# A change to a kernel

A Trainium2 kernel in Tile. Each change is traced through the code before it is run; then its result is given, and at the end why.

## The inputs

From the reference program:

~~~python
D_MODEL = 1024
BATCH = 1
SEQ = 1024
DEPTH = 1
DEC_BATCH = 1
DEC_SEQ = 32
PAST_LEN = 512
CHUNK = 64
Q_BLOCK = 128
H_A = 8
NOPE = 64
ROPE = 32
DV = 64
Q_RANK = 384
KV_RANK = 256
ROPE_BASE = 10000.0
H_B = 8
D_HB = 64
D_FF = 2816
CONV_W = 3
EPS = 1e-6
NEG = -1e30
MLA_SCALE = (NOPE + ROPE) ** -0.5
SB_SCALE = D_HB ** -0.5
IN_SPLITS = [int(v) for v in np.cumsum([Q_RANK, KV_RANK, ROPE, H_B * D_HB, H_B * D_HB, H_B * D_HB, D_MODEL])]
N_IN = Q_RANK + KV_RANK + ROPE + 3 * H_B * D_HB + 2 * D_MODEL
kernel_name = "mla_stickbreaking_gated_hybrid_streaming_step"
_drawn_inputs = setup_inputs
def setup_inputs(seed: int = 0) -> dict:
    key = jax.random.key(seed)
    ks = iter(jax.random.split(key, 40))
    nrm = lambda shape, s=1.0: jax.random.normal(next(ks), shape, jnp.float32) * s
    gain = lambda n: 1.0 + nrm((DEPTH, n), 0.05)
    L = DEPTH
    return {
        "x_prompt": nrm((BATCH, SEQ, D_MODEL)),
        "x_sample": nrm((DEC_BATCH, DEC_SEQ, D_MODEL)),
        "cache_mla_ckv": nrm((L, DEC_BATCH, PAST_LEN, KV_RANK)),
        "cache_mla_krope": nrm((L, DEC_BATCH, PAST_LEN, ROPE)),
        "cache_sb_k": nrm((L, DEC_BATCH, PAST_LEN, H_B, D_HB)),
        "cache_sb_v": nrm((L, DEC_BATCH, PAST_LEN, H_B, D_HB)),
        "state_ffn_conv": nrm((L, DEC_BATCH, CONV_W - 1, 2 * D_FF)),
        "c_prompt": nrm((BATCH, D_MODEL)),
        "c_sample": nrm((DEC_BATCH, D_MODEL)),
        "w_ada": nrm((L, D_MODEL, 6 * D_MODEL), D_MODEL ** -0.5),
        "b_ada": nrm((L, 6 * D_MODEL), 0.01),
        "g_pre_mix": gain(D_MODEL),
        "g_post_mix": gain(D_MODEL),
        "g_pre_ffn": gain(D_MODEL),
        "g_post_ffn": gain(D_MODEL),
        "w_in": nrm((L, D_MODEL, N_IN), D_MODEL ** -0.5),
        "g_q_lat": gain(Q_RANK),
        "w_uq": nrm((L, Q_RANK, H_A * (NOPE + ROPE)), Q_RANK ** -0.5),
        "g_kv_lat": gain(KV_RANK),
        "w_uk": nrm((L, KV_RANK, H_A * NOPE), KV_RANK ** -0.5),
        "w_uv": nrm((L, KV_RANK, H_A * DV), KV_RANK ** -0.5),
        "w_proj_a": nrm((L, H_A * DV, D_MODEL), (H_A * DV) ** -0.5),
        "w_proj_b": nrm((L, H_B * D_HB, D_MODEL), (H_B * D_HB) ** -0.5),
        "w_out": nrm((L, D_MODEL, D_MODEL), D_MODEL ** -0.5),
        "w_up": nrm((L, D_MODEL, 2 * D_FF), D_MODEL ** -0.5),
        "conv_w": nrm((L, CONV_W, 2 * D_FF), CONV_W ** -0.5),
        "conv_b": nrm((L, 2 * D_FF), 0.01),
        "w_down": nrm((L, D_FF, D_MODEL), D_FF ** -0.5),
    }
def setup_inputs(seed=0):
    import zlib
    import numpy as np
    out = dict(_drawn_inputs(seed))
    spreads = {}
    factors = {'cache_mla_krope': 2.693, 'b_ada': 3.413, 'g_q_lat': 8.0, 'conv_b': 8.0}
    for name, (base, spread) in spreads.items():
        noise = np.random.default_rng([zlib.crc32(name.encode()), seed]).standard_normal(out[name].shape)
        drawn = base * np.exp(spread * noise) if base else spread * noise
        out[name] = __import__('jax').numpy.asarray(drawn.astype(out[name].dtype))
    for name, factor in factors.items():
        out[name] = (out[name] * factor).astype(out[name].dtype)
    return out
~~~

## The kernel

This version passes the check below. Parts that the changes do not touch are left out, as marked.

~~~python
import numpy as np
from contextlib import ExitStack
import concourse.bass as bass
import concourse.tile as tile
from concourse import mybir
F32 = mybir.dt.float32
F32R = mybir.dt.float32r
BF16 = mybir.dt.bfloat16
AF = mybir.ActivationFunctionType
ALU = mybir.AluOpType
AX = mybir.AxisListType
PSUM = bass.MemoryType.PSUM
DRAM = bass.MemoryType.DRAM
P = 128
D = 1024
KT = 8
TP = 1024
TS = 32
T = TP + TS
NB = 352
PAST = 512
KS = PAST + TS
NH = 8
FF = 2816
NCH = FF // P
EPS = 1e-6
NEG = -1e30
N_IN = 4256
BIG = 1056
# ... lines 30 to 35 stand in the diff
        self.n = 0
        self.in_w = []
    def nm(self, s):
        self.n += 1
        return f"{s}_{self.n}"
    BUFS = {"A": 5, "Q": 3, "big": 3, "o": 2, "QZ": 1, "t": 5, "mh": 3, "ml": 3, "ada": 1, "G": 1, "Gs": 1, "xs": 1, "jk": 1, "s": 3, "pv": 1, "tr": 2, "mm": 2, "KSm": 1, "VSm": 1, "ObH": 1, "ObL": 1}
    def tl(self, pool, shape, dt=F32, tag=None):
        return pool.tile(shape, dt, tag=tag, name=self.nm(tag or "t"), bufs=self.BUFS.get(tag))
    def bank(self, tag):
        return self.tl(self.ps, [P, 512], F32, tag)
    def hi(self, out, in_, scale=1.0):
        self.nc.scalar.activation(out, in_, AF.Identity, scale=scale)
    def lo(self, out, full, hi):
        self.nc.vector.tensor_tensor(out, full, hi.bitcast(F32), ALU.subtract)
    def mm3(self, ps, lh, ll, rh, rl, start, stop):
        m = self.nc.tensor.matmul
        m(ps, lh, rh, start=start, stop=False)
        m(ps, lh, rl, start=False, stop=False)
        m(ps, ll, rh, start=False, stop=stop)
    def wload(self, parts):
        nc = self.nc
        raw = self.tl(self.W, [P, 1024], F32, "wr")
        for c0, n, src, k in parts:
            nc.sync.dma_start(raw[:, c0 : c0 + n].rearrange("p (k c) -> p k c", k=k), src)
        return raw
    def wsplit(self, raw, n=1024):
        h = self.tl(self.W, [P, 1024], F32R, "wh")
        l = self.tl(self.W, [P, 1024], F32R, "wl")
        self.hi(h[:, :n], raw[:, :n])
        self.lo(l[:, :n], raw[:, :n], h[:, :n])
        return h, l
    def rstd(self, ss, n, rows):
        nc = self.nc
        v = self.tl(self.sm, [P, 1], F32, "rv")
        r = self.tl(self.sm, [P, 1], F32, "rs")
        nc.gpsimd.tensor_scalar(v[:rows], ss[:rows], 1.0 / n, EPS, ALU.mult, ALU.add)
        nc.gpsimd.tensor_tensor(r[:rows], v[:rows], self.mhalf[:rows], ALU.pow)
        return r
    def sumsq(self, src, rows, pool, tag, width=1024):
        junk = self.tl(pool, [P, width], F32, tag)
        junk = (junk.bitcast(BF16) if width == 512 else junk)[:, : src.shape[-1]]
        ss = self.tl(self.sm, [P, 1], F32, "ss")
        self.nc.scalar.activation(junk[:rows], src, AF.Square, accum_out=ss[:rows])
        return ss
    def consts(self):
        nc, a = self.nc, self.a
        nc.scalar.preload_act_table_set("natural_log_exp_and_others")
        c = self.cp = self.ctx.enter_context(self.tc.tile_pool(name="const", bufs=1))
        self.sm = self.ctx.enter_context(self.tc.tile_pool(name="small", bufs=4))
        self.ps = self.ctx.enter_context(self.tc.tile_pool(name="ps", bufs=2, space=PSUM))
        self.dr = self.ctx.enter_context(self.tc.tile_pool(name="scratch", bufs=1, space=DRAM))
        self.W = self.ctx.enter_context(self.tc.tile_pool(name="w", bufs=2))
        def ct(shape, dt=F32, name="c"):
            return c.tile(shape, dt, name=self.nm(name))
        self.idt = ct([P, P])
        nc.sync.dma_start(self.idt, a["k_ident"])
        self.idb = ct([P, P], BF16)
        nc.vector.tensor_copy(self.idb, self.idt)
# ... lines 94 to 100 left out
        self.sel = ct([P, P])
        nc.sync.dma_start(self.sel, a["k_sel"])
# ... lines 103 to 106 left out
        self.cvT = ct([P, 6, 44])
        self.adaT = ct([P, 6, 8, 2])
        self.g1 = ct([P, 8, 2])
        self.g2 = ct([P, 8, 2])
        self.CV = ct([P, 4, 44])
    def rows_T(self, ps, v, srcs, dma):
        for r0, n, x in srcs:
            dma(v[r0 : r0 + n], x.rearrange("(k p) -> k p", p=P))
        n = v.shape[0]
        self.nc.tensor.transpose(ps[:, :n], v, self.idt[:n, :n])
        return ps[:, :n]
    def late_vectors(self):
        nc, a = self.nc, self.a
        v = self.tl(self.At, [P, TP], F32, "A")
        ps = self.bank("tr")
# ... lines 122 to 128 left out
    def ada_prep(self, tp):
# ... lines 130 to 139 left out
        nc.scalar.activation(sg, cr, AF.Exp, scale=-1.0)
# ... lines 141 to 143 left out
        ps = self.bank("tr")
# ... lines 145 to 148 left out
        self.gtd = self.dr.tile([2, 2, D], F32, name="gtd")
# ... lines 150 to 180 left out
    def gain(self, out, v, g0, k0=0, n=8):
# ... lines 182 to 188 left out
        ps = self.bank("s")
# ... lines 190 to 197 left out
        tr = self.bank("s")
# ... lines 199 to 206 left out
    def norm_T(self, t0, xs, g, sv, tp, k0=0, k1=KT):
        nc = self.nc
        if t0 < 8:
# ... lines 210 to 212 left out
            for k in range(k0, k1, m):
                tr = self.bank("tr")
                f = self.tl(tp, [P, 512], F32, "hf").rearrange("p (k c) -> p k c", k=m)
                for e in range(m):
                    kc = slice((k + e) * P, (k + e) * P + P)
# ... lines 218 to 220 left out
                for e in range(m):
                    nc.scalar.activation(f[:, e], tr[:, e * n : e * n + n], AF.Identity,
                                         bias=self.adaT[:, sv, k + e, 0:1], scale=g[:, k + e, 0:1])
# ... lines 224 to 238 left out
    def quarters(self, dst, src, eng=None):
        for j in range(4):
            c = slice(j * 256, j * 256 + 256)
            if eng is None:
                self.nc.sync.dma_start(dst[32 * j : 32 * j + 32], src[:, c])
            else:
                eng.dma_start(dst[:, c], src[32 * j : 32 * j + 32])
    def rstd_s(self, f, tp):
        nc = self.nc
        junk = self.tl(tp, [P, 512], F32, "hf")[:, :256]
        ss = self.tl(self.sm, [P, 1], F32, "ss")
        nc.scalar.activation(junk, f, AF.Square, accum_out=ss)
        ps = self.bank("tr")
        nc.tensor.matmul(ps[:, 0:1], self.sel, ss, start=True, stop=True)
        tot = self.tl(self.sm, [P, 1], F32, "tot")
        nc.vector.tensor_copy(tot, ps[:, 0:1])
        return self.rstd(tot, D, P)
    def new_H(self):
        self.Hp = self.tc.alloc_tile_pool(name=self.nm("H"), bufs=1, side="right", reuse_waits="tile")
        self.Hht = self.Hp.tile([P, KT, T], F32R, name=self.nm("hh"))
        self.Hlt = self.Hp.tile([P, KT, T], F32R, name=self.nm("hl"))
        self.Hh = [self.Hht[:, k] for k in range(KT)]
        self.Hl = [self.Hlt[:, k] for k in range(KT)]
    def stage_h(self):
# ... lines 263 to 265 left out
        with self.tc.tile_pool(name="st_h", bufs=2, reuse_waits="tile") as tp, self.tc.tile_pool(name="wada", bufs=8, reuse_waits="tile") as wp:
            self.ada_prep(tp)
            xts = []
            def load(t):
                x = self.tl(wp, [P, D], F32, "x")
                nc.sync.dma_start(x, a["x_prompt"][0, t * P : (t + 1) * P])
                nc.vector.tensor_scalar(x, x, self.rstd(self.sumsq(x, P, tp, "jk0", 1024), D, P), None, ALU.mult)
                xts.append(x)
# ... lines 274 to 285 left out
            xs = self.tl(tp, [P, 256], F32, "xs")
# ... lines 287 to 295 left out
    def mtile(self, wh, wl, xh, xl, blocks, nk, tags="mm"):
        tags = tags.split()
        for i, (c0, n) in enumerate(blocks):
            ps = self.bank(tags[i % len(tags)])
            for k in range(nk):
                self.mm3(ps[:, :n], wh[:, k], wl[:, k], xh[k][:, c0 : c0 + n], xl[k][:, c0 : c0 + n],
                         k == 0, k == nk - 1)
            yield c0, n, ps
    BLK = ((0, NB), (NB, NB), (2 * NB, NB))
    def w_in_tile(self, c0):
        if self.in_w:
            return self.in_w.pop(0)
        raw = self.wload([(0, 1024, self.a["w_in"][0, :, c0 : c0 + P].rearrange("(k p) c -> p k c", p=P), 8)])
# ... lines 309 to 313 left out
        for t0 in (0, 4, 8):
# ... lines 315 to 320 left out
    def sb_pair(self, p):
        nc, a = self.nc, self.a
        q0, k0, v0 = 672 + p * P, 672 + 512 + p * P, 672 + 1024 + p * P
        Qe = self.tl(self.Sp, [P, TP], F32R, "Q")
        Qo = self.tl(self.Sp, [P, TP], F32R, "Q")
        wh, wl = self.w_in_tile(q0)
        for c0, n, ps in self.mtile(wh, wl, self.Hh, self.Hl, self.BLK, KT):
# ... lines 328 to 331 left out
            st = nc.vector.scalar_tensor_tensor
# ... lines 333 to 340 left out
        wh, wl = self.w_in_tile(k0)
        for c0, n, ps in self.mtile(wh, wl, self.Hh, self.Hl, self.BLK, KT, "mm" if p else "s"):
# ... lines 343 to 351 left out
        def ev_out(name, after=None):
            def ev(tr, t0, n, r):
                st = self.tl(self.Sp, [P, 512], F32, "nat")
# ... lines 355 to 367 left out
        wh, wl = self.w_in_tile(v0)
        for c0, n, ps in self.mtile(wh, wl, self.Hh, self.Hl, self.BLK, KT):
# ... lines 370 to 393 left out
        A = self.tl(self.At, [P, TP], F32, "A")
        for ps, c0, n in pieces:
# ... lines 396 to 402 left out
        for ps, c0, n in pieces:
# ... lines 404 to 409 left out
        B = self.tl(self.At, [P, TP], F32, "A")
        np_ = len(pieces)
        mx = self.tl(self.sm, [P, 2], F32, "mx")
        for i, (ps, c0, n) in enumerate(pieces):
# ... lines 414 to 419 left out
        sm = self.tl(self.sm, [P, 2], F32, "sum")
        for i, (ps, c0, n) in enumerate(pieces):
# ... lines 422 to 431 left out
    def attend(self, h, score, weights, V, od, order=(0, 1, 2, 3)):
# ... lines 433 to 477 left out
        tr = self.bank("tr")
# ... lines 479 to 481 left out
        tr = self.bank("tr")
# ... lines 483 to 504 left out
        hs = slice(4 * b, 4 * b + 4)
# ... lines 506 to 511 left out
        mm = [self.tl(self.At, [P, TP], F32, "A") for _ in range(2)]
# ... lines 513 to 530 left out
        B = self.sb_weights(pieces, KS)
# ... lines 532 to 540 left out
    def gates(self, ms):
        nc = self.nc
        for m in ms:
            wh, wl = self.w_in_tile(2208 + m * P)
            if self.ada_todo:
                self.ada_step(2, self.W, self.At)
            for c0, n, ps in self.mtile(wh, wl, self.Hh, self.Hl, self.BLK, KT):
                g = self.tl(self.At, [P, 512], F32, "nat")
                nc.vector.tensor_copy(g[:, :n], ps[:, :n])
                nc.gpsimd.dma_start(self.gd[m, :, c0 : c0 + n], g[:, :n])
    def att_pools(self):
        nc = self.nc
        self.sm2 = self.At = self.tc.alloc_tile_pool(name="att", bufs=2, reuse_waits="tile")
# ... lines 554 to 568 left out
        self.x1d = self.dr.tile([8, P, D], F32, name="x1d")
        self.x1s = self.dr.tile([P, 256], F32, name="x1s")
    def stage_sb(self):
        nc = self.nc
        S = self.Sp = self.tc.alloc_tile_pool(name="sb", bufs=2, reuse_waits="tile")
# ... lines 574 to 589 left out
        for c0, w in self.BLK:
# ... lines 591 to 609 left out
    def stage_lat(self):
        nc, a = self.nc, self.a
        L = self.Lp = self.tc.alloc_tile_pool(name="lat", bufs=1, reuse_waits="tile")
        t1 = lambda w, dt=F32R: L.tile([P, w], dt, name=self.nm("lat"))
# ... lines 614 to 622 left out
        lp = self.tc.alloc_tile_pool(name="lt", bufs=2, reuse_waits="tile")
        def latent(m0, n, pool, tag):
            f = []
            for m in range(m0, m0 + n):
                x = self.tl(pool, [P, T], F32, tag)
                f.append(x)
                wh, wl = self.w_in_tile(m * P)
# ... lines 630 to 632 left out
        def ckv_out():
# ... lines 634 to 637 left out
            for t in range(0, 9, 2):
                tr = self.bank("tr")
                st = self.tl(self.At, [P, 512], F32, "nat")
# ... lines 641 to 652 left out
        raw = self.wload([(0, 256, a["w_in"][0, :, 640:672].rearrange("(k p) c -> p k c", p=P), 8)])
# ... lines 654 to 662 left out
        for c0, n, ps in self.mtile(hv, lv, self.Hh, self.Hl, self.BLK, KT):
# ... lines 664 to 673 left out
        tr = self.bank("tr")
# ... lines 675 to 677 left out
        st = self.tl(self.At, [P, 512], F32, "nat")
# ... lines 679 to 693 left out
        tr = self.bank("tr")
# ... lines 695 to 702 left out
    def stage_mla(self):
        nc, a = self.nc, self.a
        M = self.tc.alloc_tile_pool(name="mla", bufs=2, side="right", reuse_waits="tile")
# ... lines 706 to 714 left out
        for p in range(4):
            raw = self.wload([
# ... lines 717 to 750 left out
            if p % 2 == 0:
                hf = p // 2
                raw = self.wload([(0, 512, a["w_uv"][0, :, hf * 256 : hf * 256 + 256]
# ... lines 754 to 784 left out
    def mla_sample_keys(self, M):
# ... lines 786 to 788 left out
        cc = self.tl(self.At, [P, TP], F32, "A")
# ... lines 790 to 801 left out
    def mla_sample(self, b, M, QZ, QR):
# ... lines 803 to 809 left out
        raw = self.wload([(0, 512, a["w_uk"][0, :, bc].rearrange("(k p) c -> p k c", p=P), 2),
# ... lines 811 to 841 left out
    def proj_b(self, i, M):
        nc, a = self.nc, self.a
        NQ = T // 4
        c0 = i * NQ
# ... lines 846 to 852 left out
        for m in range(KT):
            raw = self.wload([(0, 512, a["w_proj_b"][0, :, m * P : m * P + P].rearrange("(k p) c -> p k c", p=P), 4)])
# ... lines 855 to 859 left out
    def natural(self, facc, lhs, ws, first, done=None, tags="s"):
        nc = self.nc
        n = 0
        self.added = [None, None]
        for t in range(8):
            tk = slice(t * P, t * P + P)
            for h in range(2):
                hs = slice(h * 512, h * 512 + 512)
                ps = self.bank(tags.split()[n % len(tags.split())])
                n += 1
                for i, ((lh, ll), (wh, wl)) in enumerate(zip(lhs, ws)):
                    self.mm3(ps, lh[:, tk], ll[:, tk], wh[:, hs], wl[:, hs], i == 0, i == len(lhs) - 1)
                if first:
                    nc.scalar.copy(facc[t][:, hs], ps)
                else:
                    self.added[h] = nc.vector.tensor_tensor(facc[t][:, hs], facc[t][:, hs], ps, ALU.add).ins
            if done:
                done(t)
    def natural_s(self, facc, lhs, ws, first, done=None):
        nc = self.nc
        ps = self.bank("pv")
        mm = [(x, w) for x, wl in zip(lhs, ws) for w in wl]
        for i, (x, w) in enumerate(mm):
            for j in range(4):
                nc.tensor.matmul(ps[32 * j : 32 * j + 32, :256], x, w[:, j * 256 : j * 256 + 256],
                                 start=i == 0, stop=i == len(mm) - 1)
        if first:
            nc.scalar.copy(facc[8], ps[:, :256])
        else:
            nc.vector.tensor_tensor(facc[8], facc[8], ps[:, :256], ALU.add)
        if done:
            done(8)
    def new_facc(self, pool):
        return [pool.tile([P, D] if t < 8 else [P, 256], F32, name=self.nm("facc")) for t in range(9)]
    def dsplit(self, pool, raw, tags="dh dl"):
        h, l = (self.tl(pool, [P, D], F32R, g) for g in tags.split())
        self.hi(h, raw)
        self.lo(l, raw, h)
        return h, l
    def gate_rows(self, i, gname, G, Gs, tmp, tmps):
        nc, g = self.nc, self.a[gname][0]
        nc.sync.dma_start(G, self.gtd[i, 0].partition_broadcast(P))
        nc.sync.dma_start(tmp, g.partition_broadcast(P))
        nc.vector.tensor_tensor(G, G, tmp, ALU.mult)
        for j in range(4):
            r, c = slice(32 * j, 32 * j + 32), slice(256 * j, 256 * j + 256)
            nc.sync.dma_start(Gs[r], self.gtd[i, 1, c].partition_broadcast(32))
            nc.sync.dma_start(tmps[r], g[c].partition_broadcast(32))
        nc.vector.tensor_tensor(Gs, Gs, tmps, ALU.mult)
    def post(self, f, rs, G, x, eng=None):
        nc = self.nc
        nc.vector.scalar_tensor_tensor(f, f, rs, G, ALU.mult, ALU.mult)
        (eng or nc.vector).tensor_tensor(f, f, x, ALU.add)
    def stage_merge(self):
        nc, a = self.nc, self.a
        E = self.E = self.tc.alloc_tile_pool(name="acc", bufs=1, reuse_waits="tile")
        facc = self.facc = self.new_facc(E)
        E3 = self.E3 = self.tc.alloc_tile_pool(name="work", bufs=2, reuse_waits="tile")
        O = self.tc.alloc_tile_pool(name="mrgo", bufs=1, side="right", reuse_waits="tile")
        m0 = [self.tl(E3, [P, T], F32R, g) for g in ("mh", "ml")]
        xo = {n: O.tile([P, T], F32R, name=self.nm("o" + n)) for n in "h0 h3 l3 l2 l0 h1 l1 h2".split()}
        xh, xl = ([xo[f"{c}{k}"] for k in range(4)] for c in "hl")
        for k in range(4):
            f = self.tl(E3, [P, UW], F32, "t")[:, :T]
            nc.sync.dma_start(f, self.oad[k])
            self.hi(xh[k], f)
            self.lo(xl[k], f, xh[k])
        lhs, lhs_s, ws = [], [], []
        def nat(n, first=False, done=None):
            b = lambda x: x.bitcast(F32)
            self.natural_s(facc, lhs_s[:n], [(b(h), b(l)) for h, l in ws[:n]], first, done)
            self.natural(facc, lhs[:n], ws[:n], first, done)
            del lhs[:n], lhs_s[:n], ws[:n]
        for m in range(KT):
            mc = slice(m * P, (m + 1) * P)
            raw = self.wload([(0, 512, a["w_proj_a"][0, :, mc].rearrange("(k p) c -> p k c", p=P), 4)])
            h, l = (x[:, :512].rearrange("p (k c) -> p k c", k=4) for x in self.wsplit(raw, 512))
            gs = []
            for s in (0, 1):
                g = self.tl(E3, [P, UW], F32, "t")[:, :T]
                nc.sync.dma_start(g, self.gd[8 * s + m])
                nc.scalar.activation(g, g, AF.Sigmoid)
                gs.append(g)
            mh, ml = m0 if m == 0 else [self.tl(E3, [P, T], F32R, g) for g in ("mh", "ml")]
            ga, gb = gs
            pb = self.tl(E3, [P, UW], F32, "t")[:, :T]
            nc.sync.dma_start(pb, self.pbd[m])
            nc.vector.tensor_tensor(gb, gb, pb, ALU.mult)
            for c0, n, ps in self.mtile(h, l, xh, xl, self.BLK, 4, "mm tr"):
                c = slice(c0, c0 + n)
                nc.vector.tensor_tensor(ga[:, c], ps[:, :n], ga[:, c], ALU.mult)
            nc.vector.tensor_tensor(ga, ga, gb, ALU.add)
            self.hi(mh, ga)
            self.lo(ml, ga, mh)
            ms = self.tl(E3, [P, TS], F32, "gs")
            nc.vector.tensor_copy(ms, ga[:, TP:T])
            lhs.append((mh, ml))
            lhs_s.append(ms)
            raw = self.tl(self.W, [P, D], F32, "wr")
            nc.sync.dma_start(raw, a["w_out"][0, mc])
            ws.append(self.dsplit(E3, raw, "dh dl" if m % 3 < 2 else "dr dr"))
# ... lines 961 to 967 stand in the diff
        xs, tmps = (self.tl(E3, [P, 512], F32, g)[:, :256] for g in ("jk", "hf"))
        self.gate_rows(0, "g_post_mix", G, Gs, tmp, tmps)
        xn, rs = [], []
        def done(t):
            f = facc[t]
            if t == 8:
                self.quarters(xs, a["x_sample"][0])
# ... lines 975 to 981 stand in the diff
                with self.tc.issue_after(self.added[1]):
                    resid(t - 1)
            if t == 7:
                resid(7)
        def resid(t):
            f = facc[t]
            x = self.tl(E3, [P, UW], F32, "t")[:, :D]
            nc.sync.dma_start(x, a["x_prompt"][0, t * P : (t + 1) * P])
            self.post(f, rs[t], G, x, None)
            nc.sync.dma_start(self.x1d[t], f)
# ... lines 992 to 1123 stand in the diff
        self.att_pools()
        self.stage_sb()
# ... lines 1126 to 1132 stand in the diff
_INS = ["x_prompt", "x_sample", "cache_mla_ckv", "cache_mla_krope", "cache_sb_k", "cache_sb_v", "state_ffn_conv",
        "c_prompt", "c_sample", "w_ada", "b_ada", "g_pre_mix", "g_post_mix", "g_pre_ffn", "g_post_ffn", "w_in",
        "g_q_lat", "w_uq", "g_kv_lat", "w_uk", "w_uv", "w_proj_a", "w_proj_b", "w_out", "w_up", "conv_w", "conv_b",
        "w_down"]
_OUTS = [("y_p", (1, TP, D)), ("y_s", (1, TS, D)),
         ("ckv_p", (1, 1, TP, 256)), ("krope_p", (1, 1, TP, 32)), ("sbk_p", (1, 1, TP, 8, 64)),
         ("sbv_p", (1, 1, TP, 8, 64)), ("conv_p", (1, 1, 2, 2 * FF)),
         ("ckv_s", (1, 1, TS, 256)), ("krope_s", (1, 1, TS, 32)), ("sbk_s", (1, 1, TS, 8, 64)),
         ("sbv_s", (1, 1, TS, 8, 64)), ("conv_s", (1, 1, 2, 2 * FF))]
def _constants():
    f = np.float32
    pos = np.concatenate([np.arange(TP), PAST + np.arange(TS)]).astype(f)
    inv = f(10000.0) ** (-np.arange(0, 32, 2, dtype=f) / f(32))
    ang = (pos[:, None] * inv[None, :]).astype(f)
    c, s = np.cos(ang).astype(f).T, np.sin(ang).astype(f).T
    cc, ss = np.concatenate([c, c]), np.concatenate([-s, s])
    scale = f(96 ** -0.5)
    ropeq = (np.concatenate([np.ones((64, T), f), cc, ss]) * scale).astype(f)
    ropek = np.concatenate([cc, cc, ss, ss]).astype(f)
    i, j = np.arange(P)[:, None], np.arange(P)[None, :]
    m1 = np.where(j < i, f(0), f(NEG)).astype(f)
    m2 = np.where(np.arange(272)[None, :] - 240 < i % TS, f(0), f(NEG)).astype(f)
    return {"k_ident": np.eye(P, dtype=f), "k_sel": np.where(i % TS == j % TS, f(1), f(0)).astype(f),
            "k_mask": np.ascontiguousarray(np.concatenate([m1, m2], 1)),
            "k_ropeq": np.ascontiguousarray(ropeq), "k_ropek": np.ascontiguousarray(ropek)}
def kernel(**inputs):
    import concourse.bacc as _bacc
    from concourse.bass_utils import run_bass_kernel_spmd as _run
    nc = _bacc.Bacc("TRN2", target_bir_lowering=False, num_devices=1)
# ... lines 1162 to 1164 left out
    for n, x in host.items():
        arrays[f"in_{n}_dram"] = x
        a[n] = nc.dram_tensor(f"in_{n}_dram", x.shape, mybir.dt.from_np(x.dtype), kind="ExternalInput").ap()
    for i, (n, shape) in enumerate(_OUTS):
        a[n] = nc.dram_tensor(f"out_{i}_dram", shape, F32, kind="ExternalOutput").ap()
# ... lines 1170 to 1173 left out
~~~

## The check

Each version is built for the chip and then run in the instruction-level simulator with its race detector on. The run must end, and the outputs must be finite and agree with the reference within bounds. A version can fail by a data race, a semaphore race, a deadlock, NaN or inf, wrong values, a read of memory that it has not written, or a refusal by the build. The simulator fills memory that was never written with NaN and refuses most reads of bytes that still belong to an earlier tile. Tile gives a tile its slot at its first write; tiles of one tag take their slots in the order in which the code first writes them, while other ready work may be reordered; a deadlock over slots is found when the kernel is built.

## Change 1, to the kernel above

~~~diff
--- before.py
+++ after.py
@@ -30,6 +30,8 @@
 NK = 2
 UW = 1060
 YW = 1058
+HC = 528
+UT = 1060
 class K:
     def __init__(self, tc, a, ctx):
         self.tc, self.nc, self.a, self.ctx = tc, tc.nc, a, ctx
@@ -961,7 +963,10 @@
             if m in (2, 4, 6):
                 nat(2 if m < 6 else 1, m == 2)
         O.release()
-        self.new_H()
+        H = self.Hp = self.tc.alloc_tile_pool(name="h2", bufs=1, side="right", reuse_waits="tile")
+        self.B1h, self.B1l, self.B2h, self.B2l = (H.tile([P, 4, HC], F32R, name=self.nm("B")) for _ in range(4))
+        Fp = self.Fp = self.tc.alloc_tile_pool(name="h2f", bufs=1, side="right", reuse_waits="tile")
+        self.f2 = Fp.tile([P, KT, HC], F32, name="f2")
         G = self.tl(E3, [P, UW], F32, "t")[:, :D]
         tmp = self.tl(E3, [P, UW], F32, "t")[:, :D]
         Gs = self.tl(E3, [P, 256], F32, "Gs")
@@ -975,7 +980,7 @@
                 self.post(f, self.rstd_s(f, E3), Gs, xs)
                 nc.gpsimd.dma_start(self.x1s, f)
                 nc.vector.tensor_scalar(xs, f, self.rstd_s(f, E3), None, ALU.mult)
-                self.norm_T(8, [xs], self.g2, 3, E3)
+                self.norm_2(8, [xs], E3)
                 return
             rs.append(self.rstd(self.sumsq(f, P, E3, "jk", 512), D, P))
             if t:
@@ -992,132 +997,307 @@
             self.hi(x, f, self.rstd(self.sumsq(f, P, E3, "jk", 512), D, P))
             xn.append(x)
             if t % 2:
-                self.norm_T(t - 1, xn[-2:], self.g2, 3, E3)
-        self.up_w = [self.w_up(cc) for cc in (0, NCH)]
+                self.norm_2(t - 1, xn[-2:], E3)
+        self.up_raw = [self.w_up(0)]
+        self.up_set = [self.wsplit(self.up_raw[0])]
         nat(3, False, done)
-    def w_up(self, cc):
-        raw = self.wload([(0, 1024, self.a["w_up"][0, :, cc * P : cc * P + P].rearrange("(k p) c -> p k c", p=P), 8)])
-        return [x.rearrange("p (k c) -> p k c", k=8) for x in self.wsplit(raw)]
-    def stage_ffn(self):
-        nc, a = self.nc, self.a
-        F, facc = self.E3, self.facc
-        pend = []
+        E3.release()
+        E.release()
+    def norm_2(self, t0, xs, tp):
+        nc, g = self.nc, self.g2
+        if t0 < 8:
+            c = (t0 % 4) * P
+            cs = slice(c, c + 256)
+            for k in range(0, KT, 2):
+                tr = self.bank("tr")
+                f = self.tl(tp, [P, 512], F32, "hf").rearrange("p (k c) -> p k c", k=2) if t0 < 4 else self.f2[:, k : k + 2, cs]
+                for e in range(2):
+                    kc = slice((k + e) * P, (k + e) * P + P)
+                    for j, x in enumerate(xs):
+                        o = e * 256 + j * P
+                        nc.tensor.transpose(tr[:, o : o + P], x[:, kc], self.idt)
+                for e in range(2):
+                    nc.scalar.activation(f[:, e], tr[:, e * 256 : e * 256 + 256], AF.Identity,
+                                         bias=self.adaT[:, 3, k + e, 0:1], scale=g[:, k + e, 0:1])
+                if t0 < 4:
+                    h, l = (x[:, k % 4 : k % 4 + 2, cs] for x in ((self.B1h, self.B1l) if k < 4 else (self.B2h, self.B2l)))
+                    nc.vector.tensor_copy(h, f)
+                    self.lo(l, f, h)
+        else:
+            tr = self.bank("tr")
+            for c in range(2):
+                nc.tensor.transpose(tr[:, c * P : c * P + P], xs[0][:, c * P : c * P + P], self.idt)
+            f = self.tl(tp, [P, 512], F32, "hf")[:, :256].rearrange("p (k t) -> p k t", t=TS)
+            for k in range(KT):
+                j, c = k // 2, k % 2
+                nc.scalar.activation(f[:, k], tr[:, c * P + 32 * j : c * P + 32 * j + 32],
+                                     AF.Identity, bias=self.adaT[:, 3, k, 1:2], scale=g[:, k, 1:2])
+            for k, h, l in ((0, self.B1h, self.B1l), (4, self.B2h, self.B2l)):
+                x, h, l = f[:, k : k + 4, 0:16], h[:, :, 512:HC], l[:, :, 512:HC]
+                nc.vector.tensor_copy(h, x)
+                self.lo(l, x, h)
+            nc.vector.tensor_copy(self.f2[:, :, 512:HC], f[:, :, 16:32])
+    def w_up(self, cc, raw=None):
+        if raw is None:
+            raw = self.tl(self.W, [P, 1024], F32, "wr")
+        self.nc.sync.dma_start(raw.rearrange("p (k c) -> p k c", k=8),
+                               self.a["w_up"][0, :, cc * P : cc * P + P].rearrange("(k p) c -> p k c", p=P))
+        return raw
+    HB = ((0, 256), (256, 272))
+    def stage_up(self):
+        nc, a = self.nc, self.a
+        F = self.F = self.tc.alloc_tile_pool(name="ffn", bufs=1, reuse_waits="tile")
+        f2, B1h, B1l, B2h, B2l = self.f2, self.B1h, self.B1l, self.B2h, self.B2l
+        T4, B4, T2, T1, T3 = ([F.tile([P, 4, HC], F32R, name=self.nm("T")) for _ in range(2)] for _ in range(5))
+        bufs = {"u": 5, "S": 2, "q1": 1, "q2": 1, "q3": 1, "wh": 1, "wl": 1, "gs": 4}
+        def tl(shape, dt, tag):
+            return F.tile(shape, dt, tag=tag, name=self.nm(tag), bufs=bufs[tag])
+        self.ftl = tl
+        self.B = ((B1h, B1l), (B2h, B2l), T2, T1, T3, T4, B4)
+        def both(d, c, x):
+            self.hi(d[0][:, :, c], x)
+            self.lo(d[1][:, :, c], x, d[0][:, :, c])
+        for c0, n in ((0, 256), (256, 256), (512, 16)):
+            c = slice(c0, c0 + n)
+            tmp = lambda: tl([P, UT], F32, "u")[:, : 4 * n].rearrange("p (k c) -> p k c", k=4)
+            lo_, hi_ = f2[:, 0:4, c], f2[:, 4:8, c]
+            t1, t2, t3, t4 = tmp(), tmp(), tmp(), tmp()
+            tt = nc.vector.tensor_tensor
+            tt(t1, lo_, B1h[:, :, c].bitcast(F32), ALU.subtract)
+            tt(t1, t1, B1l[:, :, c].bitcast(F32), ALU.subtract)
+            tt(t2, hi_, t1, ALU.subtract)
+            both(T2, c, t2)
+            both(T1, c, t1)
+            nc.gpsimd.tensor_tensor(t3, hi_, lo_, ALU.subtract)
+            both(T3, c, t3)
+            tt(t4, B2h[:, :, c].bitcast(F32), t2, ALU.subtract)
+            tt(t4, t4, B2l[:, :, c].bitcast(F32), ALU.add)
+            both(T4, c, t4)
+            both(B4, c, hi_)
+        self.Fp.release()
+        self.Rp = self.tc.alloc_tile_pool(name="dn", bufs=1, side="right", reuse_waits="tile")
+        self.facc_s = F.tile([P, 256], F32, name="facc_s")
+        self.gdn = self.dr.tile([NCH, P, TP], F32, name="gdn")
+        self.n_set = 0
+        def split(raw, n=1024):
+            self.n_set += 1
+            if self.n_set == 1:
+                return self.up_set.pop()
+            if self.n_set % 3 == 0:
+                h, l = (tl([P, 1024], F32R, g) for g in ("wh", "wl"))
+                self.hi(h[:, :n], raw[:, :n])
+                self.lo(l[:, :n], raw[:, :n], h[:, :n])
+                return h, l
+            return self.wsplit(raw, n)
+        def part(s, i):
+            return [x[:, 512 * i : 512 * i + 512].rearrange("p (k c) -> p k c", k=4) for x in s]
+        def prod(ps, n, w, x, c, first):
+            m = nc.tensor.matmul
+            for k in range(4):
+                m(ps[:, :n], w[0][:, k], x[0][:, k, c], start=first and k == 0, stop=False, skip_group_check=True)
+                m(ps[:, :n], w[0][:, k], x[1][:, k, c], start=False, stop=False, skip_group_check=True)
+                m(ps[:, :n], w[1][:, k], x[0][:, k, c], start=False, stop=k == 3, skip_group_check=True)
+        def where(half, blk):
+            c0, n = self.HB[blk]
+            m = min(n, 512 - c0)
+            yield slice(0, m), slice(2 + 512 * half + c0, 2 + 512 * half + c0 + m)
+            if m < n:
+                yield slice(m, n), slice(1028 + 16 * half, 1044 + 16 * half)
         def up(ch):
+            X, Y, Z = [None] * 2, [None] * 2, [None] * 2
+            q = [[None] * 2 for _ in range(3)]
+            add = nc.vector.tensor_tensor
+            xt = ("mm", "tr")[ch % 2]
+            ra = self.up_raw.pop() if ch == 0 else self.w_up(ch, tl([P, UT], F32, "u")[:, :1024] if ch == 1 else None)
+            us = []
+            for cc in (ch, NCH + ch):
+                u = tl([P, UT], F32, "u")
+                nc.gpsimd.memset(u[:, 0:2], 0.0)
+                nc.gpsimd.tensor_copy(u[:, 1026:1028], self.cvT[:, 4:6, cc])
+                us.append(u)
+            ua, ub = us
+            q1, q2, q3 = (tl([P, HC], F32, g) for g in ("q1", "q2", "q3"))
+            cs = [slice(c0, c0 + n) for c0, n in self.HB]
+            ns = [n for _, n in self.HB]
+            def plus(u, half, b, ps, q):
+                c0 = self.HB[b][0]
+                for s, d in where(half, b):
+                    add(u[:, d], ps[:, s], q[:, c0 + s.start : c0 + s.stop], ALU.add)
+            A = split(ra)
+            for b in range(2):
+                X[b] = self.bank(xt)
+                prod(X[b], ns[b], part(A, 0), self.B[0], cs[b], True)
+                nc.scalar.copy(q1[:, cs[b]], X[b][:, : ns[b]])
+            for b in range(2):
+                Y[b] = self.bank("s")
+                prod(Y[b], ns[b], part(A, 1), self.B[1], cs[b], True)
+                plus(ua, 0, b, Y[b], q1)
+            yield
+            if ch == 1:
+                ra = self.w_up(ch)
+            rb = self.w_up(NCH + ch)
+            S1, S2 = (tl([P, 1024], F32, "S") for _ in range(2))
+            add(S1[:, 512:], rb[:, :512], rb[:, 512:], ALU.add)
+            add(S1[:, :512], S1[:, 512:], ra[:, :512], ALU.subtract)
+            A = split(S1)
+            add(S2[:, :512], ra[:, :512], rb[:, :512], ALU.subtract)
+            add(S2[:, 512:], ra[:, 512:], S1[:, :512], ALU.subtract)
+            for b in range(2):
+                prod(X[b], ns[b], part(A, 0), self.B[2], cs[b], False)
+                nc.scalar.copy(q2[:, cs[b]], X[b][:, : ns[b]])
+            for b in range(2):
+                Z[b] = self.bank("s")
+                prod(Z[b], ns[b], part(A, 1), self.B[3], cs[b], True)
+            A = split(S2)
+            for b in range(2):
+                prod(X[b], ns[b], part(A, 0), self.B[4], cs[b], False)
+                nc.scalar.copy(q3[:, cs[b]], X[b][:, : ns[b]])
+                plus(ub, 1, b, Z[b], q3)
+            A4 = split(rb[:, 512:], 512)
+            for b in range(2):
+                prod(X[b], ns[b], part(A4, 0), self.B[5], cs[b], False)
+                for s, d in where(0, b):
+                    nc.scalar.copy(ub[:, d], X[b][:, s])
+            for b in range(2):
+                prod(Z[b], ns[b], part(A, 1), self.B[6], cs[b], False)
+                plus(ua, 1, b, Z[b], q2)
             ys = []
-            ccs = (ch, NCH + ch)
-            ues = []
-            def start(cc):
-                ue = self.tl(F, [P, UW], F32, "t")
-                nc.gpsimd.memset(ue[:, 0:2], 0.0)
-                nc.gpsimd.tensor_copy(ue[:, 1026:1028], self.cvT[:, 4:6, cc])
-                ues.append((ue, *(self.up_w.pop(0) if self.up_w else self.w_up(cc))))
-            def blocks(s, blks):
-                ue, wh, wl = ues[s]
-                for c0, n, ps in self.mtile(wh, wl, self.Hh, self.Hl, blks, KT):
-                    m = min(n, TP - c0)
-                    nc.scalar.copy(ue[:, 2 + c0 : 2 + c0 + m], ps[:, :m])
-                    if m < n:
-                        nc.scalar.copy(ue[:, 1028:1060], ps[:, m:n])
-            if ch == 0:
-                for cc in ccs:
-                    start(cc)
-                for blk in self.BLK:
-                    for s in range(2):
-                        blocks(s, (blk,))
-            for s, cc in enumerate(ccs):
-                if ch:
-                    start(cc)
-                    blocks(s, self.BLK)
-                ue = ues[s][0]
-                nc.gpsimd.tensor_copy(self.CV[:, 0:2, cc], ue[:, 1024:1026])
-                nc.gpsimd.tensor_copy(self.CV[:, 2:4, cc], ue[:, 1058:1060])
-                y = self.tl(F, [P, UW], F32, "t")[:, :YW]
-                nc.scalar.activation(y, ue[:, 2:1060], AF.Identity, bias=self.cvT[:, 3, cc : cc + 1],
+            for u, cc in zip(us, (ch, NCH + ch)):
+                nc.gpsimd.tensor_copy(self.CV[:, 0:2, cc], u[:, 1024:1026])
+                nc.gpsimd.tensor_copy(self.CV[:, 2:4, cc], u[:, 1058:1060])
+                y = tl([P, UT], F32, "u")[:, :YW]
+                nc.scalar.activation(y, u[:, 2:1060], AF.Identity, bias=self.cvT[:, 3, cc : cc + 1],
                                      scale=self.cvT[:, 2, cc : cc + 1])
                 for w in (1, 0):
-                    nc.vector.scalar_tensor_tensor(y, ue[:, w : w + YW], self.cvT[:, w, cc : cc + 1], y,
+                    nc.vector.scalar_tensor_tensor(y, u[:, w : w + YW], self.cvT[:, w, cc : cc + 1], y,
                                                    ALU.mult, ALU.add)
                 ys.append(y)
             ya, yb = ys
             nc.scalar.activation(ya, ya, AF.Gelu_apprx_tanh)
             nc.vector.tensor_tensor(ya, ya, yb, ALU.mult)
-            gh, gl = ((self.tl(self.W, [P, 1024], F32R, g) for g in ("wh", "wl")) if ch == NCH - 1 else
-                      (self.tl(F, [P, T], F32R, g)[:, :TP] for g in ("mh", "ml")))
-            self.hi(gh, ya[:, :TP])
-            self.lo(gl, ya[:, :TP], gh)
-            gs = self.tl(F, [P, TS], F32, "gs")
+            nc.gpsimd.dma_start(self.gdn[ch], ya[:, :TP])
+            gs = tl([P, TS], F32, "gs")
             nc.vector.tensor_copy(gs, ya[:, 1026:1058])
-            raw = self.tl(self.W, [P, D], F32, "wr") if ch > NCH - 3 else self.tl(F, [P, D], F32, "dr")
+            self.gs.append((ch, gs))
+        self.gs = []
+        first = [up(0), up(1)]
+        for _ in range(2):
+            for u in first:
+                next(u, None)
+        for ch in range(2, NCH):
+            for _ in up(ch):
+                pass
+            if ch % 4 == 3 or ch == NCH - 2:
+                self.down_s()
+    def dn(self):
+        return self.Rp.tile([P, D], F32, tag="dr", name=self.nm("dr"), bufs=4)
+    def down_s(self, done=None):
+        nc, a = self.nc, self.a
+        ws = []
+        for ch, _ in self.gs:
+            raw = self.dn()
             nc.sync.dma_start(raw, a["w_down"][0, ch * P : ch * P + P])
-            pend.append(((gh, gl), gs, raw))
-        def split(n):
-            return [self.dsplit(F, raw) if i < 2 else self.dsplit(F, raw, "dr dr") if i == 2 else self.wsplit(raw)
-                    for i, (_, _, raw) in list(enumerate(pend))[len(ws) : n]]
-        def down(first=False, done=None):
-            n = len(ws)
-            xs, ss, raws = zip(*pend[:n])
-            b = lambda x: x.bitcast(F32)
-            sw = [(b(h), b(l)) if n > 2 else (raw,) for (h, l), raw in zip(ws, raws)]
-            self.natural_s(facc, ss, sw, first, done)
-            self.natural(facc, xs, ws, first, done, "s mm" if done else "s")
-            del pend[:n], ws[:]
-        ws = []
-        for ch in range(NCH):
-            up(ch)
-            if ch in range(3, NCH - 2, 2):
-                ws += split(2)
-                down(ch == 3)
-            if ch == NCH - 2:
-                ws += split(3)
+            ws.append((raw,))
+        facc = [None] * 8 + [self.facc_s]
+        self.natural_s(facc, [g for _, g in self.gs], ws, self.gs[0][0] == 0, done)
+        self.gs.clear()
+    def stage_down(self):
+        nc, a, tl = self.nc, self.a, self.ftl
+        slots = []
+        for x in [y for pair in self.B for y in pair]:
+            x = x.rearrange("p k c -> p (k c)")
+            slots.append((x[:, 0:1024].rearrange("p (k c) -> p k c", k=2), x[:, 1024:2048].rearrange("p (k c) -> p k c", k=2)))
+        units = {}
+        def weights(n):
+            h, kk = divmod(n, NCH // 2)
+            raw = tl([P, UT], F32, "u")[:, :1024].rearrange("p (k c) -> p k c", k=2)
+            nc.sync.dma_start(raw, a["w_down"][0, kk * 256 : kk * 256 + 256, h * 512 : h * 512 + 512]
+                              .rearrange("(k p) c -> p k c", p=P))
+            wh, wl = units[n] = slots[n % len(slots)]
+            self.hi(wh, raw)
+            self.lo(wl, raw, wh)
+        chunks = ((0, 8), (8, 8), (16, 6))
+        def gates(t, k0, n):
+            raw = self.tl(self.W, [P, 1024], F32, "wr")
+            nc.sync.dma_start(raw[:, : n * P].rearrange("p (k c) -> p k c", k=n),
+                              self.gdn[k0 : k0 + n, :, t * P : t * P + P].rearrange("k p c -> p k c"))
+            return [x.rearrange("p (k c) -> p k c", c=P) for x in self.wsplit(raw, n * P)]
+        def product(h, t, tag, w=None):
+            ps = self.bank(tag)
+            for k0, n in chunks:
+                gh, gl = gates(t, k0, n)
+                for k in range(n):
+                    kk = k0 + k
+                    if kk % 2 == 0 and w is not None:
+                        weights(w + kk // 2)
+                    wh, wl = units[h * 11 + kk // 2]
+                    self.mm3(ps, gh[:, k], gl[:, k], wh[:, kk % 2], wl[:, kk % 2], kk == 0, kk == NCH - 1)
+            return ps
         tr = self.bank("tr")
-        st = self.tl(F, [P, UW], F32, "t")[:44, :512]
+        st = tl([P, UT], F32, "u")[:44, :512]
         for j in range(4):
             nc.tensor.transpose(tr[:44, j * P : j * P + P], self.CV[:, j], self.idt)
         nc.scalar.copy(st, tr[:44])
         for j in range(4):
             dst = a["conv_p" if j < 2 else "conv_s"][0, 0, j % 2].rearrange("(k p) -> k p", p=P)
             nc.gpsimd.dma_start(dst, st[:, j * P : j * P + P])
-        G = self.tl(self.W, [P, D], F32, "wr")
-        tmp = self.tl(F, [P, UW], F32, "t")[:, :D]
-        Gs = self.tl(F, [P, 256], F32, "Gs")
-        xs, tmps = (self.tl(F, [P, 512], F32, g)[:, :256] for g in ("jk", "hf"))
-        self.gate_rows(1, "g_post_ffn", G, Gs, tmp, tmps)
-        def done(t):
-            f = facc[t]
-            if t == 8:
-                nc.sync.dma_start(xs, self.x1s)
-                self.post(f, self.rstd_s(f, F), Gs, xs)
-                self.quarters(a["y_s"][0], f, nc.gpsimd)
-                return
-            if t + 4 < 8:
-                load(t + 4)
-            if t < 7:
-                rs.append(self.rstd(self.sumsq(f, P, F, "jk", 512), D, P))
-            if t:
-                with self.tc.issue_after(self.added[t < 7]):
-                    self.post(facc[t - 1], rs[t - 1], G, xs1.pop(0))
-                nc.sync.dma_start(a["y_p"][0, t * P - P : t * P], facc[t - 1])
-            if t < 7:
-                return
-            x = xs1.pop(0)
-            hs = [slice(h * 512, h * 512 + 512) for h in range(2)]
-            s0, s1 = (self.sumsq(f[:, c], P, F, "jk", 512) for c in hs)
-            nc.gpsimd.tensor_tensor(s0, s0, s1, ALU.add)
-            r = self.rstd(s0, D, P)
-            for c in hs:
-                self.post(f[:, c], r, G[:, c], x[:, c])
-                nc.sync.dma_start(a["y_p"][0, t * P : t * P + P, c], f[:, c])
-        xs1, rs = [], []
-        def load(t):
-            xs1.append(self.tl(F, [P, UW], F32, "t")[:, :D])
-            nc.sync.dma_start(xs1[-1], self.x1d[t])
-        for t in range(4):
-            load(t)
-        ws += split(4)
-        down(done=done)
+        f0, ss0 = [], self.F.tile([P, 8], F32, name="ss0")
+        for t in range(8):
+            ps = product(0, t, ("s", "mm")[t % 2], 0 if t == 0 else None)
+            if t % 2 == 0:
+                f = self.dn()
+            x = f[:, t % 2 * 512 : t % 2 * 512 + 512]
+            f0.append(x)
+            nc.vector.tensor_copy(x, ps)
+            nc.scalar.activation(tl([P, HC], F32, "q1")[:, :512], ps, AF.Square, accum_out=ss0[:, t : t + 1])
+            if t == 1:
+                self.sample_out()
+            if t == 2:
+                G, tmp = (tl([P, 1024], F32, "S") for _ in range(2))
+                nc.sync.dma_start(G, self.gtd[1, 0].partition_broadcast(P))
+                nc.sync.dma_start(tmp, a["g_post_ffn"][0].partition_broadcast(P))
+                nc.vector.tensor_tensor(G, G, tmp, ALU.mult)
+        lo, hi = slice(0, 512), slice(512, D)
+        for t in range(8):
+            x = tl([P, UT], F32, "u")[:, :D]
+            nc.sync.dma_start(x, self.x1d[t])
+            ps = product(1, t, ("s", "mm")[t % 2], 11 if t == 0 else None)
+            s = self.tl(self.sm, [P, 1], F32, "ss")
+            nc.scalar.activation(tl([P, HC], F32, "q1")[:, :512], ps, AF.Square, accum_out=s)
+            nc.gpsimd.tensor_tensor(s, s, ss0[:, t : t + 1], ALU.add)
+            r = self.rstd(s, D, P)
+            y = tl([P, UT], F32, "u")[:, :D]
+            for c, f in ((hi, ps), (lo, f0[t])):
+                nc.vector.scalar_tensor_tensor(y[:, c], f, r, G[:, c], ALU.mult, ALU.mult)
+                nc.vector.tensor_tensor(y[:, c], y[:, c], x[:, c], ALU.add)
+                nc.sync.dma_start(a["y_p"][0, t * P : t * P + P, c], y[:, c])
+        self.F.release()
+        self.Rp.release()
         self.Hp.release()
-        F.release()
-        self.E.release()
+    def sample_out(self):
+        nc, a, tl = self.nc, self.a, self.ftl
+        g = a["g_post_ffn"][0]
+        q = tl([P, HC], F32, "q2")
+        Gs, tmp = q[:, 0:256], q[:, 256:512]
+        xs = tl([P, HC], F32, "q3")[:, :256]
+        def done(_):
+            f = self.facc_s
+            for j in range(4):
+                r, c = slice(32 * j, 32 * j + 32), slice(256 * j, 256 * j + 256)
+                nc.sync.dma_start(Gs[r], self.gtd[1, 1, c].partition_broadcast(32))
+                nc.sync.dma_start(tmp[r], g[c].partition_broadcast(32))
+            nc.vector.tensor_tensor(Gs, Gs, tmp, ALU.mult)
+            nc.sync.dma_start(xs, self.x1s)
+            junk = tl([P, HC], F32, "q1")[:, :256]
+            ss = self.tl(self.sm, [P, 1], F32, "ss")
+            nc.scalar.activation(junk, f, AF.Square, accum_out=ss)
+            ps = self.bank("tr")
+            nc.tensor.matmul(ps[:, 0:1], self.sel, ss, start=True, stop=True)
+            tot = self.tl(self.sm, [P, 1], F32, "tot")
+            nc.vector.tensor_copy(tot, ps[:, 0:1])
+            self.post(f, self.rstd(tot, D, P), Gs, xs)
+            self.quarters(a["y_s"][0], f, nc.gpsimd)
+        self.down_s(done)
     def run(self, upto=99):
         self.consts()
         self.stage_h()
@@ -1126,7 +1306,8 @@
         self.stage_lat()
         self.stage_mla()
         self.stage_merge()
-        self.stage_ffn()
+        self.stage_up()
+        self.stage_down()
 def body(tc, a):
     with ExitStack() as ctx:
         K(tc, a, ctx).run()
~~~

### Trace

1. Hunks in order.
- Constants: `HC = 528` and `UT = 1060`.
- `stage_merge`: `new_H` becomes right-side pool `h2` (four [P,4,528] tiles) plus `h2f` (`f2`, [P,8,528]). `norm_T` becomes `norm_2`. One `w_up` raw is kept in tag `wr`. E3 and E are released at the end.
- `stage_up`: new pool `ffn`, a seven-product scheme per channel pair, DRAM tile `gdn`, and `down_s` on bank `pv`.
- `stage_down`: `w_down` split into the old B/T tiles, products in `s`/`mm`, outputs `y_p`, `conv_*`, and `sample_out` for `y_s`.
- `run`: calls the two new stages.

2. `norm_2`, who writes the activations. Prompt calls come with t0 = 0, 2, 4, 6, so `c = (t0 % 4) * P` gives 0, 256, 0, 256. For t0 < 4, k = 0, 2 go to B1 and k = 4, 6 to B2, at `k % 4 : k % 4 + 2`. For t0 = 4, 6 the activation writes `f2[:, k : k + 2, cs]` directly. For t0 = 8, the quarters layout puts chunk 2j+c at transpose block c, columns 32j; `j, c = k // 2, k % 2` matches. Tokens 0..15 go to columns 512:528 of B1/B2, tokens 16..31 to `f2[:, :, 512:HC]`. Every column of B1, B2 and `f2` is written before `stage_up` reads it.

3. Is the product algebra right? Name A11/A12 the k-halves of the `ch` weights (`ra`), A21/A22 those of `rb`; B11 = B1, B21 = B2, B12 = `f2[:,0:4]`, B22 = `f2[:,4:8]`.
- t1 = B12−B11, t2 = B22−t1, t3 = B22−B12, t4 = B21−t2.
- `S1[:,512:]` = A21+A22, `S1[:,:512]` = that−A11, `S2[:,:512]` = A11−A21, `S2[:,512:]` = A12−(A21+A22−A11).
- X = A11·B11, copied to q1. Y+q1 = A11B11+A12B21, the first half of ua.
- X adds (A21+A22−A11)·t2, copied to q2; Z = (A21+A22)·t1.
- X adds (A11−A21)·t3, copied to q3. Z+q3 expands to A21B12+A22B22, the second half of ub.
- X adds A22·t4, giving A21B11+A22B21, the first half of ub.
- Z adds (A12−A21−A22+A11)·B22; Z+q2 gives A11B12+A12B22.

The tuple `(B1, B2, T2, T1, T3, T4, B4)` lines up with indices 0 to 6. The algebra closes.

4. `where` and the u layout. Half 0: block 0 to 2:258, block 1 to 258:514, then 256:272 to 1028:1044. Half 1: 514:770, 770:1026 and 1044:1060. `memset` fills 0:2 and `cvT` fills 1026:1028. All 1060 columns are written before `y` reads.

5. PSUM accumulation across reads. X is opened by `start=first and k == 0`, read by ACT, then continued with `start=False`. The Trainium skill's PSUM page says the bits stay set until the next `first_mm` on that bank and quadrant, `last_mm` has no effect, and a synchronised read mid-group is allowed. Does another group share the bank? Each X, Y, Z block owns a full `bank`, at most 272 of 512 columns. `mm` 2 + `tr` 2 + `s` 3 + `pv` 1 is 8 banks. Tile orders the ACT read against the next matmul. Closed for the bits and the order of the read.

6. Bank slots in the interleaved start. up(0) holds `mm` twice across its yield and up(1) holds `tr` twice. Their four Y tiles rotate through three `s` slots, and each is freed by `plus` in the same half. Z then takes two `s` slots. Later channels alternate `mm`/`tr`; `down_s` uses only `pv`. No cycle.

7. Tag `u`, five slots. The set-up makes 12 temporaries, at most four live per round. At the start: ua0, ub0, raw1, ua1, ub1, exactly five. y for ua0 needs a sixth allocation; raw1 ends with `split(ra)` in up(1)'s first half, because `if ch == 1: ra = self.w_up(ch)` reloads it later. The second y follows the release of ua0 after its last `scalar_tensor_tensor`. up(1) and the middle channels (two u, two y) fit.

8. Other single-slot tags. q1 of up(1) waits for up(0)'s `plus(ua, 0, b, Y[b], q1)`, already issued; q2 and q3 are written only in the second halves, up(0) first. `wr` has two slots: `up_raw` holds one until up(0)'s last read of `ra`, and `rb` takes the other; up(1)'s first weights avoid it by using `u`. Splits 3, 6, 9 and every further third one use F's `wh/wl`; the rest use W's two. At A4 only the S2 split and A4 are needed together, so reuse waits on earlier matmuls only.

9. `down_s` grouping. Flushes occur after ch 3, 7, 11, 15, 19 with four entries each, after ch 20 with one, and ch 21 goes to `sample_out`. `gs` and `dr` have four slots each. `self.gs[0][0] == 0` is true only for the first. The four j outputs start at partitions 0, 32, 64, 96, separate zero regions. Closed.

10. `stage_down` weight reuse. Fourteen tiles of 2112 elements each give h at 0:1024 and l at 1024:2048. Units 0..10 belong to h = 0 and 11..21 to h = 1; unit 14 overwrites slot 0, whose unit 0 was last read at h = 0, t = 7, earlier in code. Unit n covers rows 256·kk, matching `units[h * 11 + kk // 2]` and `kk % 2`. The last `up` reads of these tiles precede the overwrites as tracked dependencies.

11. Gates and outputs. Chunks are 8, 8 and 6; the last split writes 768 columns and `range(n)` reads only those. All 22 rows of `gdn` are written. The `dr` order is f for t=0, the sample raw, f for t=2, 4, then t=6 in the raw's slot after `natural_s`. G is written at t = 2, before the second loop. `ss0` column t is written before it is read. In the second loop x and eleven weight raws share `u`: x keeps one slot, four rotate, y comes last. `sample_out` uses q2/q3 for values and q1 for junk, without overlap in lifetime.

12. Operand legality. No GpSimd operand is in PSUM (`t3`, `s`, memset, cvT and CV copies, `rstd`). Each DVE add has one PSUM input. Matmul outputs are at most 512 fp32. `y_p` reads `ps` through one PSUM tensor plus the SBUF scalar `r` and G.

13. Space, in bytes. Ten T tiles 84480, u 21200, S 8192, q 6336, wh/wl 8192, gs 512, facc_s 1024, ss0 32: 129968. Right side 33792 + 16896 = 50688 (then 16384 for `dn`). W 24576. The sum is 205232, against about 212,800 usable, leaving about 7,500 for `const` and `small`. Printed constants: idt 512, idb 256, sel 512, cvT 1056, adaT 384, g1 and g2 128, CV 704, together 3552. The omitted constant lines decide the remainder; the old E, E3, H and W came to at least 33792 + 78544 + 67584 + 24576 = 204496, so growth over that is about 736 bytes. The total cannot be completed, but no overflow is shown.

14. Pool order. E3 then E are released before F opens on the left; `h2f` is released before `dn`, then F, `dn` and `h2` are released in stack order. `gdn`, `x1d` and `x1s` are DRAM tiles with tracked accesses.

15. Weighing. No fault was followed to a failure. The residual risks are the tight space sum and the rounding of the seven-product scheme, which still carries hi/lo splits on every operand. The riskiest new access is the continued accumulation into X after ACT has read it; `start=first and k == 0` with one group per bank keeps the bits set, and Tile orders the ACT read. The forecast is a pass.

Verdict before the run: it passes the check (chance of passing: 82 in 100).

### Result

The version passed the check.

## Why change 1 passed

A near version deadlocked:

~~~text
DeadlockException: Deadlock detected!
Tile wr_2430_12392 (needed by I-12393, InstDMACopy from kernel.py::61) is waiting for a slot of tag 'wr' of pool 'w' (bufs=2); all of that tag's slots are held by wr_2257_11622, wr_2418_12320.
Tile dr_2619_14226 (needed by I-14227, InstDMACopy from kernel.py::1193) is waiting for a slot of tag 'dr' of pool 'dn' (bufs=4); all of that tag's slots are held by dr_2510_13224, dr_2511_13226, dr_2512_13228, dr_2513_13230.
If the tiles on a line above must be live at the same time, raise bufs= for their tag or give some of them another tag.
  line 1345, in kernel: with tile.TileContext(nc) as tc:
~~~

From that version to this one:

~~~diff
--- before.py
+++ after.py
@@ -1038,6 +1038,10 @@
                 self.lo(l, x, h)
             nc.vector.tensor_copy(self.f2[:, :, 512:HC], f[:, :, 16:32])
-    def w_up(self, cc):
-        return self.wload([(0, 1024, self.a["w_up"][0, :, cc * P : cc * P + P].rearrange("(k p) c -> p k c", p=P), 8)])
+    def w_up(self, cc, raw=None):
+        if raw is None:
+            raw = self.tl(self.W, [P, 1024], F32, "wr")
+        self.nc.sync.dma_start(raw.rearrange("p (k c) -> p k c", k=8),
+                               self.a["w_up"][0, :, cc * P : cc * P + P].rearrange("(k p) c -> p k c", p=P))
+        return raw
     HB = ((0, 256), (256, 272))
     def stage_up(self):
@@ -1105,5 +1109,5 @@
             add = nc.vector.tensor_tensor
             xt = ("mm", "tr")[ch % 2]
-            ra = self.up_raw.pop() if ch == 0 else self.w_up(ch)
+            ra = self.up_raw.pop() if ch == 0 else self.w_up(ch, tl([P, UT], F32, "u")[:, :1024] if ch == 1 else None)
             us = []
             for cc in (ch, NCH + ch):
@@ -1130,4 +1134,6 @@
                 plus(ua, 0, b, Y[b], q1)
             yield
+            if ch == 1:
+                ra = self.w_up(ch)
             rb = self.w_up(NCH + ch)
             S1, S2 = (tl([P, 1024], F32, "S") for _ in range(2))
~~~

The easiest place to break was tag `wr`, `bufs=2`, in the interleaved start. Python issues up(0) to its `yield`, up(1) to its `yield`, then up(0)'s rest. The ch 0 raw stays live past the `yield`, because `add(S1[:, :512], S1[:, 512:], ra[:, :512], ALU.subtract)` and the `S2` lines still read it, and they follow `rb`.

In the near version `ra = ... self.w_up(ch)` for ch 1 took the second slot, also live past its `yield`. Then `rb = self.w_up(NCH + ch)` of ch 0 had no slot, and ch 0's `ra` cannot end before that `rb`. The message fits: wr_2430 waits, held by wr_2257 and wr_2418, likely `rb` of ch 0, `ra` of ch 0 and `ra` of ch 1. The `dr` line is likely downstream: four raws wait for `gs` that never come.

Here `tl([P, UT], F32, "u")[:, :1024] if ch == 1` puts ch 1's first weights in `u`, ended by `split(ra)`. `if ch == 1: ra = self.w_up(ch)` reloads them after ch 0's raws. `u` holds exactly five, and `raw1` frees one before the first y. The rule, that a tile waits until a holder's last reader is done, comes from the message and the code.

The trace in hindsight. The forecast was right. Step 8 decided it: "up(1)'s first weights avoid it by using `u`", with step 7's five-slot count and `raw1` ending at `split(ra)`. Step 12's "Each DVE add has one PSUM input" should read at most one, since the `S1` and `S2` lines read none. Recounted: 129968 + 50688 + 24576 = 205232; the old sum is 204496; growth is 736; there are 12 set-up temporaries; `down_s` flushes follow ch 3, 7, 11, 15, 19 and 20. Step 13 left the space total open because constant lines are left out; the build's success settles it. The run also settles, for the checker, the rounding doubt of step 15 and the mid-group reads of step 5; on a chip these are not run.

To carry over. When two iterations are interleaved across a `yield`, count per tag the tiles that stay live past it, and where they hold all of that tag's slots (`bufs`), check that the next allocation of that tag does not precede the last read of every holder.
